# A change to a kernel

A Trainium2 kernel in raw Bass. Each change is traced through the code before it is run; then its result is given, and at the end why.

## The inputs

From the reference program:

~~~python
D_MODEL = 2048
BATCH = 1
SEQ = 256
DEPTH = 1
HEAD_DIM = 128
MIX_WIDTH = D_MODEL
A_HEADS = MIX_WIDTH // (2 * HEAD_DIM)
B_HEADS = MIX_WIDTH // (2 * HEAD_DIM)
A_WIDTH = A_HEADS * HEAD_DIM
B_WIDTH = B_HEADS * HEAD_DIM
DIFF_DIM = HEAD_DIM // 2
IN_WIDTH = 3 * A_WIDTH + 3 * B_WIDTH
DILATED_CONFIGS = ((128, 1), (512, 4), (2048, 16))
ROPE_THETA = 500000.0
ROPE_FRACTION = 4
D_FF = ((-(-8 * D_MODEL // 3) + 255) // 256) * 256
Q_BLOCK = 128
RMS_EPS = 1e-6
SUBLN_EPS = 1e-5
NEG_INF = -1e30
RET_HEADS = 4
RET_HEAD_DIM = 256
RET_WIDTH = RET_HEADS * RET_HEAD_DIM
RET_CHUNK = 128
RET_ROPE_THETA = 10000.0
MOBA_HEADS = 8
MOBA_HEAD_DIM = 128
MOBA_WIDTH = MOBA_HEADS * MOBA_HEAD_DIM
MOBA_BLOCK = 256
MOBA_TOPK = 3
MOBA_Q_CHUNK = 64
ROT_DIM = MOBA_HEAD_DIM // 4
D_FF_2 = 5632
CONV_WIDTH = 3
EPS = 1e-6
IN_SIZES = (RET_WIDTH, RET_WIDTH, RET_WIDTH, RET_WIDTH,
            MOBA_WIDTH, MOBA_WIDTH, MOBA_WIDTH,
            D_MODEL, D_MODEL)
def setup_inputs(seed=0):
    out = dict(first_inputs(seed))
    for name, value in second_inputs(seed + 1).items():
        if name != "x":
            out[name + "_2"] = value
    return out
def setup_inputs(seed=0):
    import zlib
    import numpy as np
    out = dict(_drawn_inputs(seed))
    spreads = {}
    factors = {'lambda_qk': 8.0,
     'subln': 3.861,
     'norm_ffn': 3.301,
     'ret_norm_w_2': 3.313,
     'conv_b_2': 8.0}
    for name, (base, spread) in spreads.items():
        noise = np.random.default_rng([zlib.crc32(name.encode()), seed]).standard_normal(out[name].shape)
        drawn = base * np.exp(spread * noise) if base else spread * noise
        out[name] = __import__('jax').numpy.asarray(drawn.astype(out[name].dtype))
    for name, factor in factors.items():
        out[name] = (out[name] * factor).astype(out[name].dtype)
    return out
~~~

## The kernel

This version passes the check below. Parts that the changes do not touch are left out, as marked.

~~~python
from collections import namedtuple
from contextlib import ExitStack
import numpy as np
import concourse.bass as bass
from concourse import mybir
from concourse.alu_op_type import AluOpType as ALU
F32 = mybir.dt.float32
F32R = mybir.dt.float32r
ACT = mybir.ActivationFunctionType
AX_X = mybir.AxisListType.X
P = 128
S = 256
# ... lines 13 to 16 left out
C = 4
Q = D // N
FF = 5632
NF = FF // N
HD = 128
RD = 256
# ... lines 23 to 93 left out
UNITS = {("round", r): Unit(2, 3, 2) if KIND[r] == "R" else Unit(0, 1, 1) for r in UNIT_ROUNDS}
# ... lines 95 to 153 left out
    def load(weight, row, col, release, slots=RING):
# ... lines 155 to 162 left out
        for col in cols:
# ... lines 164 to 246 left out
def plan_pairs():
# ... lines 248 to 255 left out
    def ffn(which, first):
        alternate([(f"ffn{which}", 0, "a"), (f"ffn{which}", 0, "b")], first)
        for i in range(1, NF):
            group((f"ffn{which}", i, "sums"), first)
            if "E1" in order_of(which, i):
                for n in range(Q):
                    group((f"ffn{which}_down", i - 1, n), 1 - first)
            else:
                alternate([(f"ffn{which}_down", i - 1, n) for n in range(Q)], first)
        alternate([(f"ffn{which}_down", NF - 1, n) for n in range(Q)], first)
# ... lines 266 to 302 left out
def turn_bank(i, which, half):
    return 0 if i in (1, NF - 1) and (which, half) == ("a", 1) else 3
def plan_misc_banks():
    used = [0] * 4
    before = {}
    def piece(key, banks):
        before[key] = {b: used[b] for b in banks}
# ... lines 310 to 330 left out
    def steps(t0, t1):
        for t in range(t0, t1):
            if t in UNIT_STEP and UNIT_STEP[t][1] == "P1":
                piece(("unit", UNIT_STEP[t][0]), (UNITS[UNIT_STEP[t][0]].bank,))
# ... lines 335 to 360 left out
    for i in range(NF):
        if i:
            piece(("sums2", i), (0, 1, 2))
        for which in ("ab" if i == 0 else "ba"):
            for half in range(2):
                piece((f"ffn2{which}", i, half), (turn_bank(i, which, half),))
    return before
def build(nc, ins, out):
    ctx = ExitStack()
    base = DMA_SCRATCH + 128
    def place(name, shape, dtype, at):
        return nc.alloc_sbuf_tensor_at(name, shape, dtype, offset=at)
    KB = 1024
# ... lines 374 to 379 left out
    ph = base + 144 * KB
# ... lines 381 to 438 left out
    mg_last_lo = place("merged_last_lo", [P, C, S], F32R, z + 20 * KB)
    h2_hi = place("h2_hi", [P, C, S], F32R, ph)
    h2_lo = place("h2_lo", [P, C, S], F32R, ph + 4 * KB)
    u_a = place("u_a", [P, TOK, N], F32, ph + 8 * KB)
    u_b = place("u_b", [P, TOK, N], F32, ph + 12 * KB)
    conv_a = place("conv_a", [P, C, S], F32, ph + 16 * KB)
# ... lines 445 to 450 stand in the diff
    def small(name, *shape):
        nonlocal at
        t = place(name, [P, *shape], F32, at)
        at += 4 * int(np.prod(shape))
        at += -at % 32
        return t
    ident = small("ident", P)
    gains = small("gains", N_GAINS)
    taps = small("taps", 4, 2 * FF // P)
# ... lines 460 to 480 left out
    misc = ctx.enter_context(nc.psum_tensor("misc", [P, 4, N], F32))
    def sem(name):
        return ctx.enter_context(nc.semaphore(name))
# ... lines 484 to 490 left out
    drained = [sem(f"misc{b}_drained") for b in range(4)]
# ... lines 492 to 524 left out
    y_normed = sem("y_normed")
    y_turned = sem("y_turned")
    out_hi_done = sem("out_hi_done")
    hid_turned = sem("hid_turned")
    hid_hi_done = sem("hid_hi_done")
    merged_ready = sem("merged_ready")
    merged_turned = sem("merged_turned")
# ... lines 532 to 539 stand in the diff
    h2_ready = sem("h2_ready")
    dve_link = sem("dve_link")
    hid_ready = sem("hid_ready")
    sum_ready = sem("weight_sum_ready")
    s_sum_ready = sem("s_sum_ready")
    s_hi_done = sem("s_hi_done")
    s_lo_done = sem("s_lo_done")
# ... lines 547 to 560 left out
    before = plan_misc_banks()
# ... lines 562 to 570 left out
    def bank_read(eng, key, b):
        eng.wait_ge(drained[b], before[key][b] + 1)
# ... lines 573 to 576 left out
    def unit_keys(stage):
        u = UNITS[stage]
        return (*stage, u.a_group), (*stage, u.b_group)
    def x_quarter(eng, stage, q):
        group_read(eng, {1: ("down", 3, q), 2: ("ffn1_down", NF - 1, q), 4: ("merge_down", Q - 1, q),
                         5: ("ffn2_down", NF - 1, q)}[stage])
    def pair_tiles(key):
# ... lines 584 to 591 stand in the diff
            return sig_moba, sig_ret
        if KIND[r] == "R":
            return ret_g, v2
        return (stage1_k, stage1) if r < 4 else (stage2_k, stage2)
    def tile_of(w, row, col):
        return w[bass.ds(row, C * P), bass.ds(col, N)].rearrange("(c p) n -> p c n", p=P)
    def part(r):
# ... lines 599 to 602 left out
    def _(sp):
# ... lines 604 to 608 left out
        for k, ld in enumerate(loads):
# ... lines 610 to 613 left out
            sp.dma_start(raw_tile(ld.slot), tile_of(ins[ld.weight][0], ld.row, ld.col)).then_inc(
# ... lines 615 to 622 left out
    def _(pool):
        def load(dst, src, signal):
            pool.dma_start(dst, src).then_inc(signal, 16)
# ... lines 626 to 631 left out
        load(taps[:], ins["taps"], tables_loaded)
        pool.wait_ge(tile_used, FFN1_T + 1)
        load(final_row[:], ins["norm_final"].partition_broadcast(P), row_loaded)
        for i in range(1, NF):
            for n in range(Q):
                group_read(pool, ("ffn1_down", i - 1, n))
                k = n % 2
                pool.dma_start(x[:, :, n * N:(n + 1) * N], staged[k][:], accum_op=ALU.add).then_inc(staged_added[k], 16)
# ... lines 640 to 645 left out
        for i in range(2, NF - 1):
            for n in range(Q):
                group_read(pool, ("ffn2_down", i - 1, n))
                k = n % 2
                pool.dma_start(x[:, :, n * N:(n + 1) * N], staged[k][:], accum_op=ALU.add).then_inc(staged_added[k], 16)
# ... lines 651 to 653 left out
    def _(pe):
        def products(t, parts, first=True, last=True, shared=False, between=None, signal=tile_used):
# ... lines 656 to 658 left out
            for (bank, hi, lo), first in zip(parts, firsts):
                if between is not None and bank is parts[-1][0]:
                    between()
                for j in range(C):
                    if t < FIRST:
                        pe.wait_ge(first_lo_ready, C * t + j + 1)
                    nc.tensor.matmul(bank, hi[:, j, :], w_hi[:, t % RING, j, :], start=first and j == 0, stop=False,
                                     skip_group_check=shared)
                    nc.tensor.matmul(bank, hi[:, j, :], w_lo[:, t % RING, j, :], start=False, stop=False,
                                     skip_group_check=shared)
                    end = nc.tensor.matmul(bank, lo[:, j, :], w_hi[:, t % RING, j, :], start=False,
                                           stop=last and j == C - 1, skip_group_check=shared)
            end.then_inc(signal, 1)
        def wide_products(t, parts):
            pe.wait_ge(lo_ready, t + 1)
            for bank, hi, lo, j0, new in parts:
                for j in range(2):
                    nc.tensor.matmul(bank, hi[:, j, :], w_hi[:, t % RING, j0 + j, :], start=new and j == 0, stop=False,
                                     skip_group_check=True)
                    nc.tensor.matmul(bank, hi[:, j, :], w_lo[:, t % RING, j0 + j, :], start=False, stop=False,
                                     skip_group_check=True)
                    end = nc.tensor.matmul(bank, lo[:, j, :], w_hi[:, t % RING, j0 + j, :], start=False, stop=True,
                                           skip_group_check=True)
            end.then_inc(tile_used, 1)
        def both(banks, a_hi, a_lo):
            return [(bank, a_hi[:, :, tok * P:(tok + 1) * P], a_lo[:, :, tok * P:(tok + 1) * P])
                    for tok, bank in enumerate(banks)]
# ... lines 686 to 691 left out
        def bank_free(b, use):
            if isinstance(use, int) and use == 0:
                return
            pe.wait_ge(drained[b], use)
# ... lines 696 to 698 left out
        def turn(src, banks):
            for j in range(C):
                for tok in range(TOK):
                    end = nc.tensor.transpose(
                        misc[:, banks[j // 2], (j % 2) * S + tok * P:(j % 2) * S + (tok + 1) * P],
                        src[:, tok, j * P:(j + 1) * P], ident[:, :])
            return end
        def turn_half(src, half, bank):
            for j in (2 * half, 2 * half + 1):
                for tok in range(TOK):
                    end = nc.tensor.transpose(misc[:, bank, j % 2 * S + tok * P:j % 2 * S + (tok + 1) * P],
                                              src[:, tok, j * P:(j + 1) * P], ident[:, :])
# ... lines 711 to 719 left out
        def xt_ready(phase, q):
            for b, use in before[("xt", phase, q)].items():
                pe.wait_ge(drained[b], use + 1)
        def attention(t):
            for r in range(8):
                s = attention_part(r, t)
                q_t, k_t, v, probs, p_t = (qt1, kt1, v1, probs1, pt1) if r < 4 else (qt2, kt2, v2, probs2, pt2)
                if KIND[r] == "R":
                    if 0 <= s < 2:
                        h = s
                        if h == 0:
                            for j in range(2):
                                for b in (0, 1):
                                    pe.wait_ge(drained[b], before[("turn", r, j)][b] + 1)
# ... lines 734 to 741 left out
                    if 1 <= s < 3:
# ... lines 743 to 745 left out
                        pe.wait_ge(drained[h], before[("scores", r, h)][h] + 1)
# ... lines 747 to 757 left out
                if 2 <= s < 6:
# ... lines 759 to 761 left out
                    src = probs[:, h % 2, 0] if r < 4 else probs[:, h % 2]
                    for kt in range(TOK):
                        for qt in range(TOK):
# ... lines 765 to 767 left out
                            end = nc.tensor.transpose(misc[:, 2, at:at + P], src[:, qt, kt * P:(kt + 1) * P],
                                                      ident[:, :])
                    end.then_inc(probs_turned, 1)
                if 0 <= s < 4:
                    h = s
                    if h == 0:
                        for j in range(2):
                            for b in (0, 1):
                                pe.wait_ge(drained[b], before[("turn", r, j)][b] + 1)
# ... lines 777 to 791 left out
                if 3 <= s < 7:
# ... lines 793 to 795 left out
                    pe.wait_ge(drained[2], before[("probs", r, h)][2] + 1)
# ... lines 797 to 818 left out
        def stage_turn(t):
            for r in range(8):
                if t in turn_steps(r):
# ... lines 822 to 825 left out
                    if j and ("round", r) in UNITS and KIND[r] != "R":
                        src = stage1_k if r < 4 else stage2_k
                    else:
                        src = stage1 if r < 4 else stage2
                    turn(src, (0, 1)).then_inc(stage_turned, 1)
# ... lines 831 to 850 left out
        def down(t0, what, i, a_hi, a_lo, after=None):
# ... lines 852 to 925 left out
        def pair_of_columns(stage, after):
            a_key, b_key = unit_keys(stage)
            bank = UNITS[stage].bank
# ... lines 929 to 954 left out
        def y_ready(i):
            if KIND[i] == "B":
                for b in (2, 3):
                    pe.wait_ge(drained[b], before[("out", i)][b] + 1)
            else:
                pe.wait_ge(drained[3], before[("values", i, 3)][3] + 1)
# ... lines 961 to 1011 left out
        def ret_ready():
            for r in (4, 5):
                for b in (2, 3):
                    pe.wait_ge(drained[b], before[("out", r)][b] + 1)
        def moba_ready():
            pe.wait_ge(drained[3], before[("values", 7, 3)][3] + 1)
# ... lines 1018 to 1032 left out
        def merge_down(t, n, after=None, a=(mg_hi, mg_lo)):
# ... lines 1034 to 1066 left out
        def ffn2_after(i):
            wide = "E1" in order_of(2, i)
# ... lines 1069 to 1105 left out
    def _(act):
# ... lines 1107 to 1122 left out
        def copy(dst, src, scale=1.0, func=ACT.Copy, **kw):
            return nc.scalar.activation(dst, src, func, scale=scale, **kw)
        def read_group(t, key, dst, scales, func=ACT.Copy):
# ... lines 1126 to 1128 left out
            copy(dst[:, 1, :], acc[:, pair, 1, :], scales[:, 1:2], func).then_inc(pair_read[pair], 1)
        def s_hi_piece(phase, dst, src):
            act.wait_ge(s_sum_ready, S_PHASES.index(phase) + 1)
            copy(dst[:], src[:]).then_inc(s_hi_done, 1)
# ... lines 1133 to 1151 left out
        def attention(t):
            for r in range(8):
# ... lines 1154 to 1157 left out
                if KIND[r] == "R":
                    if 1 <= s < 3:
                        h = s - 1
                        act.wait_ge(values_done, HEAD0[r] + h + 1)
                        for qt in range(TOK):
                            src = misc[:, 2 + h, qt * RD:(qt + 1) * RD]
# ... lines 1164 to 1168 left out
                        copy(ret_o[:, :, h * RD:(h + 1) * RD],
                             misc[:, 2 + h, :].rearrange("p (a b) -> p a b", a=TOK)).then_inc(drained[2 + h], 1)
# ... lines 1171 to 1196 left out
                if 2 <= s < 6:
# ... lines 1198 to 1205 left out
                    end.then_inc(drained[2], 1)
                if 0 <= s < 4:
# ... lines 1208 to 1210 left out
                    if KIND[r] == "B":
                        if h >= 2:
                            act.wait_ge(probs_turned, n - 1)
                        for c in range(2):
                            for qt in range(TOK):
                                k = 2 * c + qt
                                end = nc.scalar.activation(
                                    probs[:, h % 2, c, qt, :], misc[:, c, qt * S:(qt + 1) * S], ACT.Exp,
                                    bias=npeak[:, h % 2, k:k + 1], scale=64 ** -0.5,
                                    accum_out=den[:, h % 2, k:k + 1])
                            end.then_inc(drained[c], 1)
# ... lines 1222 to 1228 left out
                if 3 <= s < 7:
                    h = s - 3
                    act.wait_ge(values_done, HEAD0[r] + h + 1)
                    if KIND[r] == "B":
                        copy(ybuf[:, :, h * HD:(h + 1) * HD],
                             misc[:, 3, 0:S].rearrange("p (a b) -> p a b", a=TOK)).then_inc(drained[3], 1)
                    else:
# ... lines 1236 to 1239 left out
                        copy(dst, misc[:, 3, 0:S]).then_inc(yhi_done, 1)
                if KIND[r] == "B" and s == 6:
                    act.wait_ge(drained[3], before[("values", r, 3)][3] + 1)
# ... lines 1243 to 1255 left out
        def pair_read_by_act(t, name, order, n, scale, banks, dst_a, dst_b, a_free, b_free):
            alpha, epsilon = banks
            if name == last_of(order, "P1", "E1"):
                act.wait_ge(tile_used, t + 1)
                a_free()
                copy(dst_a[:, 0, :], alpha, scale[:, 0:1]).then_inc(p1_copied, 1)
            if name == last_of(order, "P5", "E5"):
                act.wait_ge(tile_used, t + 1)
                b_free()
                copy(dst_b[:, 0, :], epsilon, scale[:, 0:1]).then_inc(p5_copied, 1)
            if name == last_of(order, "P7", "E73"):
                act.wait_ge(tile_used, t + 1)
                copy(dst_a[:, 1, :], alpha, scale[:, 1:2]).then_inc(p7_copied, 1)
        def pair_of_columns(t):
# ... lines 1270 to 1273 left out
            scale = rstd[:, 0, :] if kind == "round" and r < 4 else rstd[:, 3, :]
# ... lines 1275 to 1294 left out
            pair_read_by_act(t, name, pair_order(stage), nth(stage), scale, (alpha, epsilon), dst_a, dst_b, a_free, b_free)
        def projections(t):
            for r in range(8):
                rs = rstd[:, 0, :] if r < 4 else rstd[:, 3, :]
                plain = r not in UNIT_ROUNDS
                for j in range(2):
# ... lines 1301 to 1304 left out
                    if t == turn_steps(r)[j]:
                        act.wait_ge(stage_turned, 2 * r + j + 1)
                        dst = (qt1, kt1)[j] if r < 4 else (qt2, kt2)[j]
                        copy(dst[:, 0:2, :], misc[:, 0, :].rearrange("p (a b) -> p a b", a=2)).then_inc(drained[0], 1)
# ... lines 1309 to 1336 left out
        copy(sub8[:, :], gains[:, G_SUBLN:G_SUBLN + 1], 1.0 - LAM_INIT).then_inc(sub8_done, 1)
# ... lines 1338 to 1348 left out
        def stage_quarter(ffn, i, t, n):
# ... lines 1350 to 1354 left out
            copy(staged[m % 2][:], acc[:, pair_of(key)]).then_inc(pair_read[pair_of(key)], 1)
# ... lines 1356 to 1358 left out
        def hid_hi_half(i, half):
            act.wait_ge(hid_turned, 2 * i + half + 1)
            copy(ht_hi[:, 2 * half:2 * half + 2, :],
                 misc[:, 3, :].rearrange("p (a b) -> p a b", a=2)).then_inc(hid_hi_done, 1)
        def hid_hi(i, dst=ht_hi):
            act.wait_ge(hid_turned, 2 * (NF - 1) + 1)
            for b in range(2):
                copy(dst[:, 2 * b:2 * b + 2, :],
                     misc[:, b, :].rearrange("p (a b) -> p a b", a=2)).then_inc(hid_hi_done, 1)
        def products_read(ffn, i, t, name, dst_a, dst_b):
            stage = (f"ffn{ffn}", i)
            pair_read_by_act(t, name, order_of(ffn, i), nth(stage), rstd[:, 1 if ffn == 1 else 4, :],
                             pair_tiles((*stage, "sums")), dst_a, dst_b,
                             lambda: act.wait_ge(*((hid_ready, i) if ffn == 1 else (conv_done[0], 4 * i))),
                             lambda: act.wait_ge(*((hid_turned, 2 * i) if ffn == 1 else (conv_done[1], 4 * i))))
        for k in range(8):
# ... lines 1375 to 1382 left out
            if k == 4:
                s_hi_piece("ffn1", s1_hi, s_sum)
                act.wait_ge(wide_sum_ready, 1)
                copy(wide_hi[:], wide_sum[:]).then_inc(wide_hi_done, 1)
        for i in range(1, NF):
            for k, name in enumerate(order_of(1, i)):
# ... lines 1389 to 1393 left out
                silus = ('D2', 'D3') if i < NF - 1 else ("P4", "D0")
# ... lines 1395 to 1397 left out
                if i == NF - 1 and name == "D1":
# ... lines 1399 to 1428 left out
        def merged_hi(n, dst=mg_hi):
            act.wait_ge(merged_turned, n + 1)
            for b in range(2):
                copy(dst[:, 2 * b:2 * b + 2, :],
# ... lines 1433 to 1445 left out
        for n in range(1, Q):
            stage = ("merge", n)
            for name in merge_order(n):
# ... lines 1449 to 1465 left out
                if n == Q - 1 and name == "D1":
                    merged_hi(n, mg_last_hi)
                if n < Q - 1 and name == "D3":
# ... lines 1469 to 1471 left out
            t = MERGE_T[Q] + k
            split(t + LEAD)
            pieces(t)
        def last_tap(i, which, half):
            act.wait_ge(ua_turned if which == "a" else ub_turned, 2 * i + half + 1)
            if i:
# ... lines 1478 to 1488 stand in the diff
        def product_hi(i, dst=h2_hi):
            act.wait_ge(prod_done, i + 1)
            copy(dst[:], conv_a[:]).then_inc(h2_hi_done, 1)
        for k in range(8):
            t = FFN2_T + k
            split(t + LEAD)
# ... lines 1495 to 1501 left out
            if k == 4:
                s_hi_piece("ffn2", s2_hi, s_sum)
                act.wait_ge(wide_sum_ready, 2)
                copy(wide_hi[:], wide_sum[:]).then_inc(wide_hi_done, 1)
            if k in (4, 5):
                last_tap(0, "a", k - 4)
# ... lines 1508 to 1511 left out
        for i in range(1, NF):
            wide = "E1" in order_of(2, i)
            for k, name in enumerate(order_of(2, i)):
# ... lines 1515 to 1517 left out
                if i == NF - 1 and name == "D3":
                    product_hi(i, h2_last_hi)
                split(t + LEAD)
                if i == 1 and k < 2:
                    last_tap(0, "b", k)
                if i > 2 and k == 0:
                    last_tap(i - 1, "a", 1)
# ... lines 1525 to 1527 left out
                    act.wait_ge(tile_used, STAGE_T["ffn2", i])
                    product_hi(i - 1)
                products_read(2, i, t, name, u_a, u_b)
                if name == ("D2" if wide else "P2"):
                    last_tap(i, "b", 0)
                if name == "P4":
                    last_tap(i, "b", 1)
                if name == ("D3" if wide else "D0"):
                    last_tap(i, "a", 0)
                    if not wide:
                        last_tap(i, "a", 1)
                if i == 1 and name == "D3":
                    silu_a(i)
                if wide and name[0] == "D":
                    stage_quarter(2, i, t, int(name[1]))
        split(FFN2_DOWN_T + LEAD)
        for tok in range(TOK):
            for q in range(Q):
                act.wait_ge(last_down_read, Q * tok + q + 1)
                square_sum(5, tok, q)
            act.wait_ge(var_ready, 6 + tok)
# ... lines 1549 to 1551 left out
            for q in range(2):
                xs = x[:, tok, q * N:(q + 1) * N]
                copy(xs, xs, rstd[:, 5, tok:tok + 1]).then_inc(out_act_ready, 1)
# ... lines 1555 to 1559 left out
    def _(dve):
# ... lines 1561 to 1582 left out
        def split(t):
# ... lines 1584 to 1590 left out
            if t < FIRST:
# ... lines 1592 to 1596 left out
                dve.sem_inc(lo_ready, 1)
# ... lines 1598 to 1602 left out
        def minus_hi(dst, src, hi, gain=None):
            if gain is None:
                return nc.vector.tensor_tensor(dst, src, hi.bitcast(F32), ALU.subtract)
            return nc.vector.scalar_tensor_tensor(out=dst, in0=src, scalar=gain, in1=hi.bitcast(F32),
                                                  op0=ALU.mult, op1=ALU.subtract)
        def xt_lo_piece(phase, q):
            gain = {0: gains[:, G_ATTN1:], 1: gains[:, G_FFN1:], 2: gain2[:, :], 3: gains[:, G_FFN2:]}[phase]
            banks = (0, 1) if q % 2 == 0 else (2, 3)
            for j in range(C):
# ... lines 1612 to 1616 left out
                if j % 2:
                    end.then_inc(drained[banks[j // 2]], 1)
        def pair_read_by_dve(t, name, order, n, scale, banks, dst_a, dst_b, read):
            alpha, beta, gamma, zeta, epsilon = banks
            def plus(dst, bank, tok):
                return nc.vector.scalar_tensor_tensor(out=dst, in0=bank, scalar=scale[:, tok:tok + 1], in1=dst,
                                                      op0=ALU.mult, op1=ALU.add)
# ... lines 1624 to 1635 left out
            if "epsilon" in blocks:
                dve.wait_ge(p7_copied, n)
                dve.wait_ge(tile_used, t + 1)
                done(nc.vector.scalar_tensor_tensor(out=dst_b[:, 1, :], in0=epsilon, scalar=scale[:, 1:2],
                                                    in1=dst_a[:, 1, :], op0=ALU.mult, op1=ALU.add), "epsilon")
# ... lines 1641 to 1648 left out
        def pair_of_columns(t):
# ... lines 1650 to 1652 left out
            scale = rstd[:, 0, :] if stage[0] == "round" and stage[1] < 4 else rstd[:, 3, :]
            a_key, b_key = unit_keys(stage)
            bank = UNITS[stage].bank
            banks = (misc[:, bank, :], *pair_tiles(a_key), *pair_tiles(b_key))
            read = {"epsilon": pair_read[pair_of(b_key)], "gamma": pair_read[pair_of(a_key)]}
            pair_read_by_dve(t, name, pair_order(stage), nth(stage), scale, banks, *pair_results(stage), read)
            if name == "P7":
                dve.wait_ge(p7_copied, nth(stage))
                dve.sem_inc(drained[bank], 1)
        def s_sums(phase, xt_phase, a_all, dst):
# ... lines 1663 to 1665 left out
            link(nc.vector.tensor_tensor(a_all[:], xt_hi[:, 0:2 * C, :].bitcast(F32), xt_lo[:, 0:2 * C, :].bitcast(F32),
                                         ALU.add))
# ... lines 1668 to 1670 left out
            link(nc.vector.tensor_tensor(dst[:, 0], a21, a22, ALU.add))
            link(nc.vector.tensor_tensor(dst[:, 1], dst[:, 0], a11, ALU.subtract))
            nc.vector.tensor_tensor(dst[:, 3], a12, dst[:, 1], ALU.subtract).then_inc(s_sum_ready, 1)
        def s_lo_piece(phase, lo, hi, src):
            dve.wait_ge(s_hi_done, S_PHASES.index(phase) + 1)
            nc.vector.tensor_tensor(lo[:], src[:], hi[:].bitcast(F32), ALU.subtract).then_inc(s_lo_done, 1)
        def wide_sums(xt_phase):
# ... lines 1678 to 1680 left out
            link(nc.vector.tensor_tensor(a_sum_wide[:], xt_hi[:, cs, :].bitcast(F32), xt_lo[:, cs, :].bitcast(F32), ALU.add))
# ... lines 1682 to 1684 left out
            link(nc.vector.tensor_tensor(wide_sum[:, 0], a21, a22, ALU.add))
# ... lines 1686 to 1690 left out
        def add_group(t, key):
# ... lines 1692 to 1694 left out
            nc.vector.tensor_tensor(xs, acc[:, pair], xs, ALU.add).then_inc(pair_read[pair], 1)
        def gain_quarter(q):
            for tok in range(TOK):
                xs = x[:, tok, q * N:(q + 1) * N]
                end = nc.vector.tensor_tensor(xs, xs, final_row[:, q * N:(q + 1) * N], ALU.mult)
            end.then_inc(x_gained, 1)
        def variance(zn):
            dve.wait_ge(sumsq_done, 8 * (zn + 1))
            link(nc.vector.tensor_reduce(var[:, zn, :], sumsq[:, zn], AX_X, ALU.add))
            if zn == 3:
                for tok in range(TOK):
                    end = nc.vector.tensor_scalar(var[:, zn, tok:tok + 1], var[:, zn, tok:tok + 1],
                                                  rstd[:, 2, tok:tok + 1], rstd[:, 2, tok:tok + 1], ALU.mult, ALU.mult)
                link(end)
            nc.vector.tensor_scalar(var[:, zn, :], var[:, zn, :], 1.0 / D, 1e-6, ALU.mult,
                                    ALU.add).then_inc(var_ready, 1)
        def inverse(zn):
# ... lines 1712 to 1714 left out
            else:
                link(nc.vector.reciprocal(rstd[:, zn, :], sd[:, zn, :]))
                nc.vector.tensor_tensor(rstd[:, zn, :], rstd[:, zn, :], rstd[:, 2, :],
                                        ALU.mult).then_inc(rstd_ready, 1)
        def rope(r, j):
# ... lines 1720 to 1738 left out
            nc.vector.tensor_tensor(xs[:, :, :, 0:rot], xs[:, :, :, 0:rot], tmp[:, :, :, :],
                                    ALU.add).then_inc(stage_roped, 1)
        def attention(t):
            for r in range(8):
# ... lines 1743 to 1745 left out
                if KIND[r] == "R":
                    if 0 <= s < 2:
# ... lines 1748 to 1753 left out
                        nc.vector.tensor_tensor(ret_s[:, h, S:], misc[:, h, S:S + P],
                                                decay[:, 2 * part(r) + h, S:], ALU.mult).then_inc(drained[h], 1)
                    if s == 2:
                        dve.wait_ge(ysq_done, 2 + 4 * (r - 3))
                        nc.vector.tensor_scalar(hvar[:, 0:4], hsum[:, 0:4], 1.0 / RD, 1e-6, ALU.mult,
                                                ALU.add).then_inc(hvar_ready, 1)
# ... lines 1760 to 1773 left out
                    if s == 5:
                        for j in range(C):
# ... lines 1776 to 1780 left out
                            if j % 2:
                                end.then_inc(drained[2 + j // 2], 1)
                    continue
                def sums():
                    h = s - 1
                    if KIND[r] == "B":
                        dve.wait_ge(drained[1], before[("scores", r, h)][1] + 1)
# ... lines 1788 to 1812 left out
                def maximum():
# ... lines 1814 to 1816 left out
                    if KIND[r] == "B":
# ... lines 1818 to 1822 left out
                        nc.vector.tensor_scalar(npeak[:, h % 2, :], peak[:, h % 2, :], -(64 ** -0.5), None,
                                                ALU.mult).then_inc(npeak_ready, 1)
                    else:
# ... lines 1826 to 1834 left out
                        end.then_inc(drained[0], 1)
                        dve.wait_ge(drained[0], before[("scores", r, h)][0] + 1)
# ... lines 1837 to 1840 left out
                        nc.vector.tensor_scalar(npeak[:, h % 2, 0:2], peak[:, h % 2, 0:2], -1.0, None,
                                                ALU.mult).then_inc(npeak_ready, 1)
# ... lines 1843 to 1848 left out
                if KIND[r] != "B" and 3 <= s < 7:
# ... lines 1850 to 1857 left out
                    end.then_inc(drained[3], 1)
                if KIND[r] == "B" and s == 6:
# ... lines 1860 to 1863 left out
                    nc.vector.tensor_scalar(hvar[:, :], hvar[:, :], 1.0 / HD, 1e-5, ALU.mult,
                                            ALU.add).then_inc(hvar_ready, 1)
# ... lines 1866 to 1868 left out
                    nc.vector.tensor_tensor(yv, yv, hrs[:, :].unsqueeze(2).to_broadcast([P, 8, HD]),
                                            ALU.mult).then_inc(y_normed, 1)
                if KIND[r] == "B" and s == 8:
                    slot = r % Y_SLOTS
                    for b in range(2):
                        dve.wait_ge(out_hi_done, 2 * (r - 2) + b + 1)
                        minus_hi(yt_lo[:, slot, 2 * b:2 * b + 2, :],
                                 misc[:, 2 + b, :].rearrange("p (a b) -> p a b", a=2),
                                 yt_hi[:, slot, 2 * b:2 * b + 2, :], sub8[:, 0:1]).then_inc(drained[2 + b], 1)
        def projections(t):
            for r in range(8):
                for j in range(2):
# ... lines 1881 to 1886 left out
                    if t == turn_steps(r)[j]:
                        dve.wait_ge(stage_turned, 2 * r + j + 1)
                        dst = (qt1, kt1)[j] if r < 4 else (qt2, kt2)[j]
                        nc.vector.tensor_copy(dst[:, 2:4, :],
                                              misc[:, 1, :].rearrange("p (a b) -> p a b", a=2)).then_inc(drained[1], 1)
# ... lines 1892 to 1899 left out
        def start(t):
            if t == 2:
                variance(0)
                dve.wait_ge(lam_loaded, 16)
                link(nc.vector.tensor_tensor(lq[:, 0:4:2, :], lq[:, 0:4:2, :], lq[:, 1:4:2, :], ALU.mult))
                nc.vector.tensor_reduce(lams[:, 0:2], lq[:, 0:4:2, :], AX_X, ALU.add).then_inc(lam_sums_ready, 1)
# ... lines 1906 to 1908 left out
                link(nc.vector.tensor_scalar(nlam[:, :], nlam[:, :], -LAM_INIT, None, ALU.add))
# ... lines 1910 to 1929 left out
        link(nc.vector.tensor_tensor(gain2[:, :], gains[:, G_FINAL:G_FINAL + KD], gains[:, G_ATTN2:G_ATTN2 + KD],
                                     ALU.mult))
# ... lines 1932 to 1943 left out
        def gated(t):
# ... lines 1945 to 1947 left out
            for tok in range(TOK):
                end = nc.vector.scalar_tensor_tensor(out=hid[:, tok, :], in0=acc[:, pair, tok, :],
                                                     scalar=rstd[:, 1, tok:tok + 1], in1=gate[:, tok, :],
                                                     op0=ALU.mult, op1=ALU.mult)
            end.then_inc(pair_read[pair], 1)
            group_read(dve, ("ffn1", 0, "b"))
            dve.sem_inc(hid_ready, 1)
        def results_read(ffn, i, t, name, dst_a, dst_b):
# ... lines 1956 to 1958 left out
            read = {"zeta": drained[2], "epsilon": pair_read[pair_of((*stage, "sums"))], "beta": drained[0],
                    "gamma": drained[1]}
            pair_read_by_dve(t, name, order_of(ffn, i), nth(stage), rstd[:, 1 if ffn == 1 else 4, :], banks, dst_a, dst_b,
                             read)
        def gated_sums(i):
# ... lines 1964 to 1966 left out
            nc.vector.tensor_tensor(hid[:], hid[:], gate[:], ALU.mult).then_inc(hid_ready, 1)
        def hid_lo_half(i, half):
            dve.wait_ge(hid_hi_done, 2 * i + half + 1)
            rows = slice(2 * half, 2 * half + 2)
            minus_hi(ht_lo[:, rows, :], misc[:, 3, :].rearrange("p (a b) -> p a b", a=2),
                     ht_hi[:, rows, :]).then_inc(drained[3], 1)
        def hid_lo(i, hi=ht_hi, lo=ht_lo):
            for b in range(2):
                dve.wait_ge(hid_hi_done, i * 2 + b + 1)
                minus_hi(lo[:, 2 * b:2 * b + 2, :], misc[:, b, :].rearrange("p (a b) -> p a b", a=2),
                         hi[:, 2 * b:2 * b + 2, :]).then_inc(drained[b], 1)
# ... lines 1978 to 1995 left out
        for i in range(1, NF):
            for k, name in enumerate(order_of(1, i)):
# ... lines 1998 to 2000 left out
                if i == NF - 1 and name == "D1":
# ... lines 2002 to 2006 left out
                if i == NF - 1 and name == "D1":
# ... lines 2008 to 2015 left out
        for t in range(ROUND_T[4], MERGE_T[0]):
# ... lines 2017 to 2032 left out
            for tok in range(TOK):
                if t == ROUND_T[5] + 2 + 2 * tok:
                    nc.vector.tensor_scalar(x[:, tok, :], x[:, tok, :], rstd[:, 2, tok:tok + 1], None, ALU.mult)
# ... lines 2036 to 2041 left out
        def merge_pieces(n, t, name):
            for j, (last_tile, sig) in enumerate((("y1", sig_ret), ("z1", sig_moba))):
# ... lines 2044 to 2051 left out
                for tok in range(TOK):
                    end = nc.vector.tensor_tensor(sig[:, tok, :], acc[:, pair, tok, :], sig[:, tok, :], ALU.mult)
                end.then_inc(pair_read[pair], 1)
            if name == "z1":
                group_read(dve, ("merge", n, 3))
                nc.vector.tensor_tensor(sig_moba[:], sig_moba[:], sig_ret[:], ALU.add).then_inc(merged_ready, 1)
        def merged_lo(n, hi=mg_hi, lo=mg_lo):
            for b in range(2):
                dve.wait_ge(merged_hi_done, n * 2 + b + 1)
                minus_hi(lo[:, 2 * b:2 * b + 2, :], misc[:, b, :].rearrange("p (a b) -> p a b", a=2),
                         hi[:, 2 * b:2 * b + 2, :]).then_inc(drained[b], 1)
# ... lines 2063 to 2070 left out
        for n in range(1, Q):
            for name in merge_order(n):
# ... lines 2073 to 2079 left out
                    add_group(t, ("merge_down", n - 1, int(name[1])))
                if n == Q - 1 and name == "D1":
                    merged_lo(n, mg_last_hi, mg_last_lo)
                if n < Q - 1 and name == "D3":
                    merged_lo(n)
        for k in range(4):
            t = MERGE_T[Q] + k
# ... lines 2087 to 2103 stand in the diff
            nc.vector.tensor_tensor(conv_a[:], conv_a[:], conv_b[:], ALU.mult).then_inc(prod_done, 1)
        def product_lo(i, hi=h2_hi, lo=h2_lo):
            dve.wait_ge(h2_hi_done, i + 1)
            nc.vector.tensor_tensor(lo[:], conv_a[:], hi[:].bitcast(F32), ALU.subtract).then_inc(h2_ready, 1)
        for k in range(8):
            t = FFN2_T + k
            split(t + LEAD)
# ... lines 2111 to 2120 left out
                s_lo_piece("ffn2", s2_lo, s2_hi, s_sum)
            if k == 5:
                wide_lo_piece(2)
                taps_on(0, "a", 0)
            if k == 6:
                taps_on(0, "a", 1)
        for i in range(1, NF):
            wide = "E1" in order_of(2, i)
            for k, name in enumerate(order_of(2, i)):
                t = STEP[("ffn2", i), name]
                if i == NF - 1 and name == "D1":
                    for half in range(2):
                        taps_on(i, "a", half)
                if i == NF - 1 and name == "D2":
                    product(i)
                if i == NF - 1 and name == "D3":
                    product_lo(i, h2_last_hi, h2_last_lo)
                if i > 2 and k == 0:
                    taps_on(i - 1, "a", 1)
                if k == (2 if i == 1 else 1):
                    product(i - 1)
                if k == (4 if i == 1 else 3):
                    product_lo(i - 1)
                split(t + LEAD)
                if i == 1 and k < 2:
                    taps_on(0, "b", k)
                results_read(2, i, t, name, u_a, u_b)
                if name == ("D2" if wide else "P2"):
                    taps_on(i, "b", 0)
                if name == "P4":
                    taps_on(i, "b", 1)
                if wide and name == "D3":
                    taps_on(i, "a", 0)
                if i == 1 and name == "D1":
                    for half in range(2):
                        taps_on(i, "a", half)
                if not wide and name[0] == "D":
                    n = int(name[1])
                    if i == NF - 1:
                        dve.wait_ge(staged_added[n % 2], 16 * ((Q * (2 * NF - 5) + n) // 2 + 1))
                    add_group(t, ("ffn2_down", i - 1, n))
        def gain_of_last(tok, q):
            dve.wait_ge(sumsq_done, 40 + Q * tok + q + 1)
            xs = x[:, tok, q * N:(q + 1) * N]
            nc.vector.tensor_tensor(xs, xs, final_row[:, q * N:(q + 1) * N], ALU.mult).then_inc(x_gained, 1)
        split(FFN2_DOWN_T + LEAD)
        dve.wait_ge(row_loaded, 32)
        for tok in range(TOK):
            for n in range(Q):
                dve.wait_ge(last_down_done, Q * tok + n + 1)
                xs = x[:, tok, n * N:(n + 1) * N]
                nc.vector.tensor_tensor(xs, last_bank(tok, n), xs, ALU.add).then_inc(last_down_read, 1)
# ... lines 2173 to 2176 left out
            link(nc.vector.tensor_reduce(var[:, 5, one], sumsq[:, 5, tok], AX_X, ALU.add))
            nc.vector.tensor_scalar(var[:, 5, one], var[:, 5, one], 1.0 / D, 1e-6, ALU.mult,
                                    ALU.add).then_inc(var_ready, 1)
# ... lines 2180 to 2184 left out
            nc.vector.tensor_scalar(xs, xs, rstd[:, 5, one], None, ALU.mult).then_inc(out_dve_ready, 1)
            xs = x[:, tok, 3 * N:]
            nc.vector.scalar_tensor_tensor(out=xs, in0=xs, scalar=rstd[:, 5, one], in1=final_row[:, 3 * N:],
                                           op0=ALU.mult, op1=ALU.mult).then_inc(out_dve_ready, 1)
# ... lines 2189 to 2217 left out
def kernel(**inputs):
# ... lines 2219 to 2225 left out
    taps = np.concatenate([inputs["conv_w_2"][0], inputs["conv_b_2"]], 0)
    arrays["taps"] = np.ascontiguousarray(taps.reshape(4, -1, P).transpose(2, 0, 1))
# ... lines 2228 to 2234 left out
~~~

## The check

Each version is built for the chip and then run in the instruction-level simulator with its race detector on. The run must end, and the outputs must be finite and agree with the reference within bounds. A version can fail by a data race, a semaphore race, a deadlock, NaN or inf, wrong values, a read of memory that it has not written, or a refusal by the build. The simulator fills memory that was never written with NaN and refuses most reads of bytes that still belong to an earlier tile.

## Change 1, to the kernel above

~~~diff
--- before.py
+++ after.py
@@ -445,6 +445,7 @@
     conv_b = place("conv_b", [P, C, S], F32, ph + 20 * KB)
     s2_hi = place("s2_hi", [P, 4, C, P], F32R, ph + 24 * KB)
     s2_lo = place("s2_lo", [P, 4, C, P], F32R, ph + 32 * KB)
+    tap0 = place("tap0", [P, 2, S], F32, ph + 56 * KB)
     h2_last_hi = place("h2_last_hi", [P, C, S], F32R, ph + 24 * KB)
     h2_last_lo = place("h2_last_lo", [P, C, S], F32R, ph + 28 * KB)
     at = ph + 75 * KB
@@ -532,8 +533,9 @@
     merged_hi_done = sem("merged_hi_done")
     ua_turned = sem("ua_turned")
     ub_turned = sem("ub_turned")
-    tap1_done = [sem("tap1_a_done"), sem("tap1_b_done")]
+    tap1_added = sem("tap1_added")
     conv_done = [sem("conv_a_done"), sem("conv_b_done")]
+    tap0_added = sem("tap0_added")
     silu_done = sem("silu_done")
     prod_done = sem("prod_done")
     h2_hi_done = sem("h2_hi_done")
@@ -584,8 +586,12 @@
         return [acc[:, pair_of(key), tok, :] for tok in range(TOK)]
     def last_bank(tok, n):
         return misc[:, n, :] if tok == 0 else acc[:, pair_of(("ffn2_down", NF - 1, n)), n // 2, :]
-    def u_turned(which, half):
+    def tap1_of(which, half):
         return (u_a if which == "a" else u_b)[:, :, half * S:(half + 1) * S]
+    def halves_turned(i, which, half):
+        if i == 0:
+            return 2 * (which == "b") + half
+        return 4 * i + 2 * (which == "a") + half
     def pair_results(stage):
         kind, r = stage
         if kind == "merge":
@@ -1478,11 +1484,20 @@
                 act.wait_ge(*((h2_ready, i) if which == "a" else (prod_done, i)))
             dst = conv_a if which == "a" else conv_b
             bank = turn_bank(i, which, half)
-            for j in (2 * half, 2 * half + 1):
-                col = i * C + ((which == "b") * FF // P + j)
-                nc.scalar.activation(dst[:, j, :], misc[:, bank, j % 2 * S:(j % 2 + 1) * S], ACT.Identity,
-                                     bias=taps[:, 3, bass.ds(col, 1)], scale=taps[:, 2, bass.ds(col, 1)])
-            copy(u_turned(which, half), misc[:, bank, :].rearrange("p (a b) -> p a b", a=2)).then_inc(drained[bank], 1)
+            before_it = halves_turned(i, which, half)
+            for w in (2, 1, 0):
+                if w == 0 and before_it:
+                    act.wait_ge(tap0_added, before_it)
+                for j in (2 * half, 2 * half + 1):
+                    col = i * C + ((which == "b") * FF // P + j)
+                    src = misc[:, bank, j % 2 * S:(j % 2 + 1) * S]
+                    if w == 2:
+                        end = nc.scalar.activation(dst[:, j, :], src, ACT.Identity, bias=taps[:, 3, bass.ds(col, 1)],
+                                                   scale=taps[:, 2, bass.ds(col, 1)])
+                    else:
+                        to = tap1_of(which, half) if w == 1 else tap0
+                        end = copy(to[:, j % 2, :], src, taps[:, w, bass.ds(col, 1)])
+            end.then_inc(drained[bank], 1)
         def silu_a(i):
             act.wait_ge(conv_done[0], 4 * (i + 1))
             nc.scalar.activation(conv_a[:], conv_a[:], ACT.Silu).then_inc(silu_done, 1)
@@ -2087,17 +2102,15 @@
             split(t + LEAD)
             pieces(t)
         def taps_on(i, which, half):
-            col = 0 if which == "a" else 1
-            dst = conv_a if which == "a" else conv_b
+            dst = (conv_a if which == "a" else conv_b)[:, 2 * half:2 * half + 2, :]
             bank_read(dve, (f"ffn2{which}", i, half), turn_bank(i, which, half))
-            for w, gone in ((1, 1), (0, 2)):
-                for j in (2 * half, 2 * half + 1):
-                    if w == 0:
-                        dve.wait_ge(tap1_done[col], 4 * i + j + 1)
-                    tap = taps[:, w, bass.ds(i * C + (col * FF // P + j), 1)]
-                    end = nc.vector.scalar_tensor_tensor(out=dst[:, j, gone:], in0=u_turned(which, half)[:, j % 2, 0:S - gone],
-                                                         scalar=tap, in1=dst[:, j, gone:], op0=ALU.mult, op1=ALU.add)
-                    end.then_inc(tap1_done[col] if w == 1 else conv_done[col], 1)
+            before_it = halves_turned(i, which, half)
+            nc.vector.tensor_tensor(dst[:, :, 1:], dst[:, :, 1:], tap1_of(which, half)[:, :, 0:S - 1],
+                                    ALU.add).then_inc(tap1_added, 1)
+            dve.wait_ge(tap1_added, before_it + 1)
+            nc.vector.tensor_tensor(dst[:, :, 2:], dst[:, :, 2:], tap0[:, :, 0:S - 2], ALU.add).then_inc(tap0_added, 1)
+            dve.wait_ge(tap0_added, before_it + 1)
+            dve.sem_inc(conv_done[0 if which == "a" else 1], 2)
         def product(i):
             dve.wait_ge(silu_done, i + 1)
             dve.wait_ge(conv_done[1], 4 * (i + 1))
~~~

### Trace

1. The hunks, in order:
   - Placement: new `tap0`, [P, 2, 256] F32, 2 KiB per partition at `ph + 56 * KB`.
   - Semaphores: the `tap1_done` pair goes; `tap1_added` and `tap0_added` arrive.
   - Helpers: `u_turned` becomes `tap1_of` (same slice of `u_a`/`u_b`); new `halves_turned` numbers the halves.
   - ACT `last_tap`: three scaled reads of the misc bank, into `conv_a`/`conv_b`, the `u` half and `tap0`, with a new wait on `tap0_added`; one increment of `drained[bank]`.
   - DVE `taps_on`: two adds over [P, 2, 255] and [P, 2, 254], two waits, and `conv_done` raised by 2.

2. Placement. `tap0` covers `ph+56K` to `ph+58K`. The neighbours printed with an offset from `ph` end at `ph+40K` (`s2_lo`, 4·4·128·4 = 8 KiB from 32K), and the small tensors start at `ph+75K`. The other tenants of `ph`, or the base they are placed from, are in omitted lines, so overlap with an older tensor cannot be settled here.

3. Numbering. `halves_turned` gives a0, a1, b0, b1 = 0, 1, 2, 3 for i=0, and b0, b1, a0, a1 = 4i to 4i+3 afterwards. `plan_misc_banks` uses `"ab" if i == 0 else "ba"`, the same order. For i=1 the numbers are 4, 5, 6, 7; for i=5 they are 20 to 23; for i=10 they are 40 to 43. DVE issues a0 at k=5, a1 at k=6, b0 and b1 in i=1 at k=0 and k=1, then b0, b1, a0, a1 per stage. The counts agree.

4. Operands. `tap1_of` is [P, 2, 256], since TOK is 2, and `[:, j % 2, :]` is [P, 256], matching the bank slice. The scale is a [P, 1] fp32 column of `taps`, as in the removed activation. The adds have shapes [P,2,255] and [P,2,254] on both sides, each in place on exactly the same addresses, with all operands starting at partition 0. That is legal for VectorE.

5. Values. Position s receives w2·u[s]+bias, then w1·u[s-1], then w0·u[s-2]. `dst[:, :, 1:]` with `0:S-1` and `dst[:, :, 2:]` with `0:S-2` do exactly that. The `u` half now holds the scaled tap rather than a raw copy, and DVE no longer multiplies. Consistent.

6. Does overwriting `u` clash with a transpose of it? `turn_half` reads columns `j*P` for j = 2·half and 2·half+1, exactly the half that `tap1_of` writes, and `last_tap` waits `ua_turned` or `ub_turned` at `2 * i + half + 1`. Ordered.

7. Is DVE's read after write in place protected? The first add increments `tap1_added`, then `dve.wait_ge(tap1_added, before_it + 1)` precedes the second; the Trainium skill warns that the drain alone does not protect such a same-engine read, and this wait does. The second add is awaited through `tap0_added` before `sem_inc(conv_done, 2)`, which matters because a sequencer increment does not itself mark completion. Two halves give 4 per stage, matching the waits `4 * i` and `4 * (i + 1)`.

8. `tap0` is one buffer for all halves. ACT waits `tap0_added >= before_it` before rewriting it, so its last reader has finished; DVE reads it after `bank_read`, and the `drained` increment sits on the last ACT instruction, in a strict FIFO queue. No race. The cost is a new dependency of ACT on DVE: half n on ACT cannot finish until half n-1 has been added by DVE. Each place therefore needs an order check.

9. Stage 0. ACT does a0 at k=4 and a1 at k=5, after `split(t + LEAD)` for k=5. DVE's `taps_on(0, "a", 0)` is at k=5, after the same split, which ACT has issued already. ACT's b0 in i=1 at k=0 needs count 2, supplied by DVE at k=6; b1 at k=1 needs 3, supplied by DVE at i=1, k=0. Each need lies at or behind ACT's own position. No cycle.

10. Wide middle stages, for example i=5. ACT does b0 at `D2`, b1 at `P4`, a0 at `D3`, and DVE uses the same names. ACT's a1 is at k=0 of i=6, needing a0 from DVE at `D3` of i=5. DVE's a1 comes before its split at that k=0. No cycle.

11. Stage i=1. Is it wide? Pool's staged loop over `ffn2_down` covers only stages 2 to NF-2, and ACT defers a1 to the next stage only under `i > 2`, so a1 of i=1 must come from `if not wide: last_tap(i, "a", 1)`. It is not wide, and its D tiles run D0, D1, D2, D3 (`alternate`). ACT therefore calls a0 and a1 back to back at `D0`.

12. For a1, `before_it` = 4 + 2 + 1 = 7. Before w == 0 ACT blocks on `tap0_added >= 7`, which needs seven halves added, the seventh being a0 (number 6). DVE adds a0 in `if i == 1 and name == "D1"`. That stands in the D1 iteration after `split(t + LEAD)` and `results_read`. So DVE must first complete that split.

13. Can DVE pass that split while ACT is held? ACT's split for the same tile is in ACT's D1 iteration, behind the blocked `last_tap` in ACT's FIFO. The bodies of both splits are omitted. What is printed: both engines run `split` for every tile, DVE increments `lo_ready`, and `wide_products` uses both `w_hi` and `w_lo` after waiting only `lo_ready`. So `lo_ready` must imply that the high part is written. Since ACT's share of the split feeds it, DVE has to wait for ACT's share before signalling. The low part is in any case a subtraction of the high part, as in `minus_hi`.

14. The cycle: ACT at D0 waits for DVE's a0 add at D1; DVE at D1 waits in `split(t_D1 + LEAD)` for ACT's split of that tile; ACT reaches it only after D0. The old `last_tap` had no DVE wait between a0 and a1 that a0 had not already met (different `u` halves, and banks 3 and 0), so this order was harmless then. Tiles are split in order, so no earlier ACT split can supply it.

15. Stage i=NF-1=10, for contrast. ACT again does a0 and a1 at `D0`, with `before_it` = 43 for a1. DVE does both a halves at the top of its `D1` iteration, before `split`. DVE needs only its D0 work, whose split ACT issued before `last_tap`. No cycle there; only i=1 has `taps_on` after the split.

16. Weighing. Arithmetic, numbering, shapes and hazards close. The single `tap0` buffer makes a1 of i=1 depend on a DVE step behind D1's split, and this cycle does not depend on timing. The open point is the unseen body of `split`; the `lo_ready` protocol supports the dependence. The overlap of `tap0` with an older tensor is unknown and ranks below. The forecast is a deadlock in stage 1 of the second FFN.

Verdict before the run: it deadlocks (chance of passing: 7 in 100).

### Result

The version deadlocked.

~~~text
DeadlockException: Deadlock detected!
simulate(): machine quiescent with 10 timeline(s) still parked — deadlock:
  Core 0: DVE waits for ACT, ACT waits for DVE.
  Core 0: DVE is stuck at I-20245 (TensorTensor, kernel.py:1616): hi_ready (Sem106) is 412 and must be >= 413. ACT I-16406 (Activation, kernel.py:1128) would add 1, but comes 3 instructions after I-16402, where ACT is stuck; 154 more instructions would add to it.
  Core 0: ACT is stuck at I-16402 (Activation, kernel.py:1130): tap0_added (Sem166) is 6 and must be >= 7. DVE I-20249 (TensorTensor, kernel.py:2111) would add 1, but comes 2 instructions after I-20245, where DVE is stuck; 37 more instructions would add to it.
  Core 0: PE is stuck at I-10905 (EventSemaphore, just before kernel.py:671): pair0_read (Sem111) is 79 and must be >= 80. ACT I-16444 (Activation, kernel.py:1130) would add 1, but comes 28 instructions after I-16402, where ACT is stuck; 35 more instructions would add to it.
  Core 0: SP is stuck at I-835 (DMACopy, kernel.py:620): lo_ready (Sem107) is 414 and must be >= 417. DVE I-20245 (TensorTensor, kernel.py:1616) would add 1, but DVE is stuck at it; 154 more instructions would add to it
~~~

## Trying a fix

Step 14 found this cycle. ACT's `tap0_added` at 6, needing 7, is the wait before a1 of stage 1 (step 12). DVE's `hi_ready` at 412, needing 413, is the split of D1's tile, standing before `taps_on`. PE and SP wait downstream.

~~~diff
--- before.py
+++ after.py
@@ -2142,5 +2142,5 @@
             for k, name in enumerate(order_of(2, i)):
                 t = STEP[("ffn2", i), name]
-                if i == NF - 1 and name == "D1":
+                if i in (1, NF - 1) and name == "D1":
                     for half in range(2):
                         taps_on(i, "a", half)
@@ -2165,7 +2165,4 @@
                 if wide and name == "D3":
                     taps_on(i, "a", 0)
-                if i == 1 and name == "D1":
-                    for half in range(2):
-                        taps_on(i, "a", half)
                 if not wide and name[0] == "D":
                     n = int(name[1])
~~~

Both a halves of stage 1 now precede D1's split on DVE, as in stage NF-1. The stuck ACT had passed its turn waits, so a0 is drained and DVE's add raises `tap0_added` to 7; a1 follows. Numbering and counts stay. Steps 9, 10 and 15 find no other cycle among the printed positions. The remaining risks are an unseen later tenant of `tap0` bytes and a hidden order in the last stages; both seem smaller than the cure. Chance of passing: 86 in 100.

The patched version passed the check.

The run confirms that the cycle in stage 1 is gone and that the check's simulator reports no fault; the patched version was not run on a chip. The patch cures the fault: it moves the adds on DVE and weakens no wait. DVE's `split(t + LEAD)` at `D1`, which the try calls the split of D1's tile, and `results_read` at `D1` now stand behind both a halves. The printed lines show no other place to mend.

## Why change 1 failed

The deciding rule is in the code and the message: a wait blocks everything behind it on its engine.

The original kernel had the same placement, but its `last_tap` for a1 had no wait on DVE that a0 had not already met. Each half kept its raw copy in its own part of `u_a` or `u_b`, so no shared `tap0` had to be freed.

A chip would hang too: the Trainium skill names unsatisfiable semaphore waits as a cause of hangs.

The trace in hindsight. Steps 11 to 14 decided it, and they hold.

Step 13 inferred from `lo_ready` that DVE's split waits for ACT, with the bodies of both splits left out; the wait on `hi_ready` settles it. Steps 10 and 11 rest on tile orders that are not printed; the stuck instructions bear out the order in stage 1.

Step 2's doubt about an overlap of `tap0` with an older tensor is not settled by the deadlock; the patched version keeps that placement and passes the simulator's check. Step 15, on the last stage, was not reached in the failing run. Its closing clause, that only i=1 has `taps_on` after the split, is too wide: the b halves and the wide stages' a0 at `D3` also stand after it, and the contrast holds only for the a halves at `D1`.

To carry over. When per-half buffers give way to one shared scratch buffer with a wait for its reader, find for each writer call where the reader frees the buffer, and check that nothing before that point on the reader's engine waits for work queued behind the writer. Check first and last stages separately, since their call order differs.
